# A change to a kernel

A Trainium2 kernel in Tile for eight cores. Each change is traced through the code before it is run; then its result is given, and at the end why.

## The reference

~~~python
import jax, jax.numpy as jnp
from jax import lax
import numpy as np
D_MODEL = 1024
BATCH = 1
SEQ = 1024
DEPTH = 1
CHUNK = 64
RET_HEADS = 4
RET_QK_DIM = 256
RET_V_DIM = 256
RET_QK = RET_HEADS * RET_QK_DIM
RET_V = RET_HEADS * RET_V_DIM
POOL_WINDOWS = (2, 4, 8, 16)
POOL_GROUPS = 4
POOL_GROUP_DIM = 256
POOL_WIDTH = POOL_GROUPS * POOL_GROUP_DIM
N_BRANCH = 2
IN_WIDTH = 2 * RET_QK + 2 * RET_V + POOL_WIDTH + N_BRANCH * D_MODEL
D_FF = 2816
ROPE_BASE = 10000.0
NORM_EPS = 1e-6
FFN_RES_WEIGHT = 0.5
kernel_name = "hybrid_retention_pool_macaron"
def rmsnorm(x, g):
    xf = x.astype(jnp.float32)
    y = xf * lax.rsqrt(jnp.mean(xf * xf, axis=-1, keepdims=True) + NORM_EPS)
    return (y * g.astype(jnp.float32)).astype(x.dtype)
def swiglu_ffn(x, w_in, w_out):
    gate, up = jnp.split(x @ w_in, 2, axis=-1)
    return (jax.nn.silu(gate) * up) @ w_out
def rotary(x):
    s, d = x.shape[1], x.shape[-1]
    half = d // 2
    inv_freq = ROPE_BASE ** (-jnp.arange(half, dtype=jnp.float32) / half)
    ang = jnp.arange(s, dtype=jnp.float32)[:, None] * inv_freq[None, :]
    cos = jnp.cos(ang)[None, :, None, :].astype(x.dtype)
    sin = jnp.sin(ang)[None, :, None, :].astype(x.dtype)
    x1, x2 = x[..., :half], x[..., half:]
    return jnp.concatenate([x1 * cos - x2 * sin, x1 * sin + x2 * cos], axis=-1)
def retention(q, k, v):
    b, s, h, dk = q.shape
    dv = v.shape[-1]
    nc = s // CHUNK
    log_gamma = jnp.log(1.0 - 2.0 ** (-5.0 - jnp.arange(h, dtype=jnp.float32)))
    idx = jnp.arange(CHUNK, dtype=jnp.float32)
    inner_decay = jnp.exp(log_gamma[:, None, None] * jnp.abs(idx[:, None] - idx[None, :]))
    q_decay = jnp.exp(log_gamma[None, :] * (idx[:, None] + 1.0))
    k_decay = jnp.exp(log_gamma[None, :] * (CHUNK - 1.0 - idx[:, None]))
    chunk_decay = jnp.exp(log_gamma * CHUNK)
    qc = q.reshape(b, nc, CHUNK, h, dk)
    kc = k.reshape(b, nc, CHUNK, h, dk)
    vc = v.reshape(b, nc, CHUNK, h, dv)
    scores = jnp.einsum("bnchd,bnshd->bnhcs", qc, kc) * inner_decay[None, None]
    inner = jnp.einsum("bnhcs,bnshe->bnche", scores, vc)
    def step(state, inp):
        q_i, k_i, v_i = inp
        cross = jnp.einsum("bchd,bhde->bche", q_i * q_decay[None, :, :, None], state)
        new_state = state * chunk_decay[None, :, None, None] + jnp.einsum(
            "bchd,bche->bhde", k_i * k_decay[None, :, :, None], v_i)
        return new_state, cross
    state0 = jnp.zeros((b, h, dk, dv), jnp.float32)
    xs = (qc.transpose(1, 0, 2, 3, 4), kc.transpose(1, 0, 2, 3, 4), vc.transpose(1, 0, 2, 3, 4))
    _, cross = lax.scan(step, state0, xs)
    out = inner + cross.transpose(1, 0, 2, 3, 4)
    return out.reshape(b, s, h, dv)
def multiscale_pool(p, w_group, scale):
    b, s, _ = p.shape
    pf = p.astype(jnp.float32).reshape(b, s, POOL_GROUPS, POOL_GROUP_DIM)
    cs = jnp.concatenate([jnp.zeros((b, 1, POOL_GROUPS, POOL_GROUP_DIM), jnp.float32),
                          jnp.cumsum(pf, axis=1)], axis=1)
    t = jnp.arange(s, dtype=jnp.float32)
    outs = []
    for g, w in enumerate(POOL_WINDOWS):
        cs_g = cs[:, :, g]
        shifted = jnp.pad(cs_g[:, : s + 1 - w], ((0, 0), (w - 1, 0), (0, 0)))
        count = jnp.minimum(t + 1.0, float(w))[None, :, None]
        outs.append((cs_g[:, 1:] - shifted) / count - pf[:, :, g])
    pooled = jnp.stack(outs, axis=2)
    mixed = jnp.einsum("bsgc,gcd->bsgd", pooled, w_group.astype(jnp.float32))
    return (mixed.reshape(b, s, POOL_WIDTH) * scale.astype(jnp.float32)).astype(p.dtype)
def setup_float32(seed: int = 0) -> dict:
    key = jax.random.key(0)
    ks = jax.random.split(key, 20)
    f32 = jnp.float32
    def nrm(k, shape, fan_in):
        return jax.random.normal(k, shape, f32) * (fan_in ** -0.5)
    def gain(k, shape):
        return 1.0 + 0.02 * jax.random.normal(k, shape, f32)
    return {
        "x": jax.random.normal(ks[0], (BATCH, SEQ, D_MODEL), f32),
        "norm_ffn1": gain(ks[1], (DEPTH, D_MODEL)),
        "ffn1_w_in": nrm(ks[2], (DEPTH, D_MODEL, 2 * D_FF), D_MODEL),
        "ffn1_w_out": nrm(ks[3], (DEPTH, D_FF, D_MODEL), D_FF),
        "norm_mix": gain(ks[4], (DEPTH, D_MODEL)),
        "w_in": nrm(ks[5], (DEPTH, D_MODEL, IN_WIDTH), D_MODEL),
        "gate_bias": 0.02 * jax.random.normal(ks[6], (DEPTH, N_BRANCH, D_MODEL), f32),
        "pool_w": nrm(ks[7], (DEPTH, POOL_GROUPS, POOL_GROUP_DIM, POOL_GROUP_DIM), POOL_GROUP_DIM),
        "pool_scale": gain(ks[8], (DEPTH, POOL_WIDTH)),
        "w_ret_up": nrm(ks[9], (DEPTH, RET_V, D_MODEL), RET_V),
        "w_pool_up": nrm(ks[10], (DEPTH, POOL_WIDTH, D_MODEL), POOL_WIDTH),
        "w_out": nrm(ks[11], (DEPTH, D_MODEL, D_MODEL), D_MODEL),
        "norm_ffn2": gain(ks[12], (DEPTH, D_MODEL)),
        "ffn2_w_in": nrm(ks[13], (DEPTH, D_MODEL, 2 * D_FF), D_MODEL),
        "ffn2_w_out": nrm(ks[14], (DEPTH, D_FF, D_MODEL), D_FF),
        "norm_final": gain(ks[15], (D_MODEL,)),
    }
def reference_float32(x, norm_ffn1, ffn1_w_in, ffn1_w_out, norm_mix, w_in, gate_bias, pool_w,
              pool_scale, w_ret_up, w_pool_up, w_out, norm_ffn2, ffn2_w_in, ffn2_w_out,
              norm_final):
    b, s, _ = x.shape
    split_points = [RET_QK, 2 * RET_QK, 2 * RET_QK + RET_V, 2 * RET_QK + 2 * RET_V,
                    2 * RET_QK + 2 * RET_V + POOL_WIDTH]
    h = x
    for l in range(DEPTH):
        h = h + FFN_RES_WEIGHT * swiglu_ffn(rmsnorm(h, norm_ffn1[l]), ffn1_w_in[l], ffn1_w_out[l])
        u = rmsnorm(h, norm_mix[l])
        proj = u @ w_in[l]
        q, k, v, g_ret, p, gates = jnp.split(proj, split_points, axis=-1)
        q = rotary(q.reshape(b, s, RET_HEADS, RET_QK_DIM))
        k = rotary(k.reshape(b, s, RET_HEADS, RET_QK_DIM)) * (RET_QK_DIM ** -0.5)
        v = v.reshape(b, s, RET_HEADS, RET_V_DIM)
        ret = retention(q.astype(jnp.float32), k.astype(jnp.float32), v.astype(jnp.float32))
        ret = ret * lax.rsqrt(jnp.mean(ret * ret, axis=-1, keepdims=True) + NORM_EPS)
        ret = ret.reshape(b, s, RET_V).astype(proj.dtype) * jax.nn.silu(g_ret)
        pool_out = multiscale_pool(p, pool_w[l], pool_scale[l])
        gate = jax.nn.sigmoid(gates.reshape(b, s, N_BRANCH, D_MODEL) + gate_bias[l])
        merged = gate[:, :, 0] * (ret @ w_ret_up[l]) + gate[:, :, 1] * (pool_out @ w_pool_up[l])
        h = h + merged @ w_out[l]
        h = h + FFN_RES_WEIGHT * swiglu_ffn(rmsnorm(h, norm_ffn2[l]), ffn2_w_in[l], ffn2_w_out[l])
    return rmsnorm(h, norm_final)
_drawn_inputs = setup_float32
def setup_float32(seed=0):
    import zlib
    import numpy as np
    out = dict(_drawn_inputs(seed))
    spreads = {}
    factors = {'norm_ffn1': 5.562,
     'norm_mix': 3.919,
     'gate_bias': 8.0,
     'pool_scale': 20.9,
     'norm_ffn2': 21.38,
     'norm_final': 8.187}
    for name, (base, spread) in spreads.items():
        noise = np.random.default_rng([zlib.crc32(name.encode()), seed]).standard_normal(out[name].shape)
        drawn = base * np.exp(spread * noise) if base else spread * noise
        out[name] = __import__('jax').numpy.asarray(drawn.astype(out[name].dtype))
    for name, factor in factors.items():
        out[name] = (out[name] * factor).astype(out[name].dtype)
    return out
def setup_inputs():
    return {k: jnp.asarray(v).astype(jnp.bfloat16) for k, v in setup_float32(0).items()}
def reference(**inputs):
    out = reference_float32(**{k: v.astype(jnp.float32) for k, v in inputs.items()})
    return jax.tree.map(lambda v: v.astype(jnp.bfloat16), out)
~~~

## The kernel

This version passes the check below. Parts that the changes do not touch are left out, as marked.

~~~python
import math
import ml_dtypes
import numpy as np
from concourse import bass, mybir
from concourse.libnrt import PhysicalAddress, logical_to_physical_core_id
from concourse.replica_groups import get_dma_mask_from_physical
BF = mybir.dt.bfloat16
F32 = mybir.dt.float32
ACT = mybir.ActivationFunctionType
ALU = mybir.AluOpType
ENG = mybir.EngineType
D = 1024
T = 256
P = 128
FF = 2816
FH = FF // 2
NJ = FH // P
KD = D // P
EPS = 1e-6
# ... lines 20 to 33 left out
def _tables():
# ... lines 35 to 41 left out
    for r in range(8):
# ... lines 43 to 65 left out
        for g in range(2):
            win = (2, 4, 8, 16)[2 * w + g]
            def band(j_pos, i_pos):
                ig = 256 * t + i_pos
                cnt = np.minimum(ig + 1.0, float(win))
                v = np.where((j_pos <= i_pos) & (j_pos > i_pos - win), 1.0 / cnt, 0.0)
# ... lines 72 to 78 left out
def kernel(tc, ins, outs):
# ... lines 80 to 86 left out
    ident_d = nc.inline_tensor(np.eye(P).astype(ml_dtypes.bfloat16), name="c_ident")
    V, S, PE, G = nc.vector, nc.scalar, nc.tensor, nc.gpsimd
    with (
        tc.tile_pool(name="wts", bufs=1) as wp,
        tc.tile_pool(name="cst", bufs=1) as cp,
        tc.tile_pool(name="per", bufs=1) as pp,
        tc.tile_pool(name="wrk", bufs=2) as kp,
        tc.tile_pool(name="ps", bufs=1, space=bass.MemoryType.PSUM) as psp,
        tc.tile_pool(name="dr", bufs=1, space=bass.MemoryType.DRAM) as dp,
        tc.manual_schedule(engines={ENG.PE, ENG.SP, ENG.Activation, ENG.DVE, ENG.Pool}),
    ):
        def acc():
            return psp.tile([P, 512], F32, name="acc", tag="acc", bufs=6)
        def trp():
            return psp.tile([P, 8, P], BF, name="trp", tag="trp", bufs=2)
        rx = {}
        for nm, shape in (
            ("f1_0", [P, D]), ("f1_1", [P, D]),
            ("st0", [P, D]), ("st1", [P, D]), ("st2", [P, D]),
            ("ph", [P, 512]),
            ("pl", [P, 4, T]), ("rt", [P, 4, T]),
# ... lines 108 to 114 stand in the diff
        pid_sp = nc.sync.partition_id()
        wsp = nc.sync.snap(pid_sp % 2)
# ... lines 117 to 122 stand in the diff
        vrow = lambda nm, pat, **k: ins[nm][:].rearrange(pat, **k)
        G.dma_start(out=vec0[:], in_=vrow("norm_ffn1", "o (c p) -> (o c) p", p=P))
        G.dma_start(out=vec[8:16], in_=vrow("norm_mix", "o (c p) -> (o c) p", p=P))
        G.dma_start(out=vec[16:24], in_=vrow("norm_ffn2", "o (c p) -> (o c) p", p=P))
        G.dma_start(out=vec[24:32], in_=vrow("gate_bias", "o b (c p) -> (o b c) p", p=P))
        G.dma_start(out=vec[32:36], in_=vrow("pool_scale", "o (c p) -> (o c) p", p=P))
        marker = cp.tile([1, 2], F32, name="marker")
        def mark():
            return G.memset(marker[:], 0.0)
        def after(load, trigger):
            tc.add_manual_dep(
                load.ins, trigger.ins.name,
                mybir.DependencyInfo(mybir.DependencyClass.Sync, mybir.DependencyReason.DATA),
                reason="the exchange goes first",
            )
        w1g = {}
        w2t = []
        def load_w1(name, gi, tag, halves=(0, 1)):
            src = ins[name][0].rearrange("(c p) f -> p c f", p=P)
            js = W1_GROUPS[gi]
            n = len(js) * P
            if halves[0] == 0:
                w1g[gi] = wp.tile([P, 2, KD, n], BF, name=f"w1_{gi}", tag=tag)
            t = w1g[gi]
            dmas = []
            for half in halves:
                off = wsp * FH + (half * FF + js[0] * P)
                dmas.append(nc.sync.dma_start(out=t[:, half], in_=src[:, :, bass.ds(off, n)]))
            return dmas[0]
        def load_ffn_out(name, parts=((0, 0, 6), (1, 0, 5))):
            src = ins[name][0].rearrange("(c p) d -> p c d", p=P)
            dmas = []
# ... lines 155 to 161 stand in the diff
        def load_sec(nm, sec, tag):
            t = wp.tile([P, KD, 512], BF, name="ws_" + nm, tag=tag)
            dma = nc.sync.dma_start(
                out=t[:].unsqueeze(2), in_=wis[:, :, bass.ds(wsp + sec, 1), :]
            )
            wsec[nm] = t
            return dma
        wup = {}
        def load_up(nm, key, tag):
            t = wp.tile([P, 2, 4, 512], BF, name="wu_" + nm, tag=tag)
            src = ins[key][0].rearrange("(h c p) e -> p h c e", h=2, p=P)
            dma = nc.sync.dma_start(out=t[:, 0:1], in_=src[:, bass.ds(wsp, 1)])
            nc.sync.dma_start(out=t[:, 1:2], in_=src[:, bass.ds(wsp * (-1) + 1, 1)])
            wup[nm] = t
            return dma
        for gi in range(5):
            load_w1("ffn1_w_in", gi, f"A{gi}")
        w2s = ins["ffn1_w_out"][0].rearrange("(c p) d -> p c d", p=P)
        for gi in range(2):
            w2t.append(wp.tile([P, (6, 5)[gi], D], BF, name=f"w2_{gi}", tag=f"w2_{gi}"))
        for n in range(2):
            for gi, (a, b) in enumerate(((0, 6), (6, 11))):
                cs = slice(n * 512, (n + 1) * 512)
                nc.sync.dma_start(out=w2t[gi][:, :, cs], in_=w2s[:, a:b, cs])
        load_sec("v", 4, "Bv")
        tabs = cp.tile([P, 2, 2, 2, T], BF, name="tabs")
        masks = cp.tile([P, 2, 384], BF, name="masks")
        pb = cp.tile([P, 2, 400], BF, name="pb")
        coef = cp.tile([P, 8], F32, name="coef")
        def load_tables(pairs):
            for dst, src in pairs:
                letters = " ".join("abcdefg"[: len(dst.shape)])
                nc.sync.dma_start(
                    out=dst[:],
                    in_=src[bass.ds(pid_sp, 1)].rearrange(f"o {letters} -> (o a) {letters[2:]}"),
                )
        gfin = cp.tile([P, D], BF, name="gfin")
        ones = cp.tile([P, P], BF, name="ones")
        V.memset(ones[:], 1.0)
        negh = cp.tile([P, 4], F32, name="negh")
        V.memset(negh[:], -0.5)
        inv256 = cp.tile([P, 1], BF, name="inv256")
# ... lines 204 to 210 stand in the diff
            replica_groups=GROUPS,
            shared_outs=[t[:] for t in rx.values()],
            sems=NSEM,
        ) as cc:
            sems = list(cc.sems)
            nxt = [0]
            def route(arm, dst_logical):
                ph = logical_to_physical_core_id(dst_logical, arm.node_id_4)
                pa = PhysicalAddress.from_phys(ph)
                return pa, get_dma_mask_from_physical(arm.pa.phys, ph)
            def take_sem():
                nxt[0] += 1
                return sems[nxt[0] - 1]
            def pair_send(dst, src):
                sem = take_sem()
                for arm in tc.SwitchCoreId([ENG.Pool], n=128):
                    pa, mask = route(arm, arm.logical ^ 1)
                    cc.remote_dma(
                        dst, src, remote_sem=sem, pid=pa.pnc, routing_id=pa.rid,
                        dma_engine_mask=mask,
                    )
                cc.wait_inc(sem, 16, acquire=[dst], expected_ns=0)
            gT = cp.tile([P, 40], F32, name="gT")
            hbias = cp.tile([P, 8], F32, name="hbias")
            def new_ss():
                return kp.tile([P, 4], F32, name="ss", tag="ss", bufs=4)
            def square(h, n, ss):
                junk = kp.tile([P, 512], BF, name="junk", tag="b16", bufs=4)
                S.activation(
                    junk[:], h[:, n * 512:(n + 1) * 512], ACT.Square,
                    scale=1.0 / 32.0, accum_out=ss[:, n:n + 1],
                )
            def square_v(src, init, dst):
                junk = kp.tile([P, 512], BF, name="junk", tag="b16", bufs=4)
                n = src.shape[1]
                V.tensor_tensor_reduce(
                    junk[:, 0:n], src, src, 1.0 / 1024.0, init, ALU.mult, ALU.add, dst
                )
            def inv_pow(ss):
                G.tensor_tensor(ss[:, 3:4], ss[:, 2:3], negh[:, 0:1], ALU.pow)
            def scale(h, ss):
                un = kp.tile([P, D], BF, name="un", tag="un", bufs=1)
                V.tensor_scalar(un[:, 0:512], h[:, 0:512], ss[:, 3:4], None, ALU.mult)
                S.activation(un[:, 512:1024], h[:, 512:1024], ACT.Copy, scale=ss[:, 3:4])
                return un
            def norm_T(un, b, goff, uT, nact=3):
                bs = slice(b * P, (b + 1) * P)
                for q in range(2):
                    pt = trp()
                    for c in range(4):
                        PE.transpose(pt[:, c, :], un[:, (q * 4 + c) * P:(q * 4 + c + 1) * P], ident[:])
                    if q == 0:
                        V.tensor_tensor(
                            uT[:, 0:4, bs], pt[:, 0:4, :],
                            gT[:, goff:goff + 4].unsqueeze(2).to_broadcast([P, 4, P]), ALU.mult,
                        )
                    else:
                        for c in range(nact):
                            S.activation(uT[:, 4 + c, bs], pt[:, c, :], ACT.Copy,
                                         scale=gT[:, goff + 4 + c:goff + 5 + c])
                        for c in range(nact, 4):
                            V.tensor_scalar(uT[:, 4 + c, bs], pt[:, c, :], gT[:, goff + 4 + c:goff + 5 + c],
                                            None, ALU.mult)
            def ffn_half(ps, uT, j, half, t0, n):
                gi = next(i for i, g in enumerate(W1_GROUPS) if j in g)
                jo = (j - W1_GROUPS[gi][0]) * P
                for k in range(KD):
                    PE.matmul(
                        ps[:, half * 256:half * 256 + n],
                        lhsT=w1g[gi][:, half, k, jo:jo + P],
# ... lines 281 to 283 left out
            def ffn_act(ps, actT, j, t0, n):
                sg = kp.tile([P, 256], BF, name="sg", tag="sg", bufs=2)
                S.activation(sg[:, 0:n], ps[:, 0:n], ACT.Silu)
                V.tensor_tensor(actT[:, j, t0:t0 + n], sg[:, 0:n], ps[:, 256:256 + n], ALU.mult)
# ... lines 288 to 293 left out
            def out_mm(lhs, rhs, nk, b, n, ps=None, ks=None):
                bs = slice(b * P, (b + 1) * P)
                ns = slice(n * 512, (n + 1) * 512)
                ps = ps or acc()
                for k in ks or range(nk):
                    PE.matmul(ps[:], lhsT=lhs[:, k, bs], rhs=rhs(k, ns), start=k == 0, stop=k == nk - 1)
                return ps
            def out_evac(ps, n, b, res, hl, sb, whole=False):
                ns = slice(n * 512, (n + 1) * 512)
                copy = S.copy(sb[:, ns], ps[:])
                V.scalar_tensor_tensor(hl[:, ns], ps[:], 0.5, res[:, ns], ALU.mult, ALU.add)
                if not whole:
                    pair_send(rx[f"f1_{b}"][:, ns], sb[:, ns])
                elif n == 1:
                    pair_send(rx[f"f1_{b}"][:], sb[:])
                return copy
            def combine_a(hl, b, ss):
                for n in range(2):
                    ns = slice(n * 512, (n + 1) * 512)
                    V.scalar_tensor_tensor(hl[:, ns], rx[f"f1_{b}"][:, ns], 0.5, hl[:, ns], ALU.mult, ALU.add)
                    square(hl, n, ss)
            def combine(hl, b, n, ss):
                ns = slice(n * 512, (n + 1) * 512)
                V.scalar_tensor_tensor(hl[:, ns], rx[f"f1_{b}"][:, ns], 0.5, hl[:, ns], ALU.mult, ALU.add)
                if n == 0:
                    square(hl, 0, ss)
                else:
                    V.tensor_scalar(ss[:, 1:2], ss[:, 0:1], EPS, None, ALU.add)
                    square_v(hl[:, ns], ss[:, 1:2], ss[:, 2:3])
                    inv_pow(ss)
            def sendbuf():
                return kp.tile([P, D], BF, name="sb", tag="sb", bufs=2)
            w2k = lambda k, ns: w2t[0][:, k, ns] if k < 6 else w2t[1][:, k - 6, ns]
            wps = acc()
            def warm_up(n):
                for i in range(n):
                    PE.matmul(wps[:], lhsT=warm[:, 0:P], rhs=warm[:], start=True, stop=True)
            warm_up(6)
            xss = [new_ss(), new_ss()]
            uT1 = pp.tile([P, KD, T], BF, name="uT1", tag="uT", bufs=2)
            vt = trp()
            PE.transpose(vt[:, 0, 0:8], vec0[:], ident[0:8, 0:8])
            warm_up(2)
            for b in range(2):
                square(xin[:, b], 0, xss[b])
                square_v(xin[:, b, 512:1024], EPS, xss[b][:, 1:2])
                if b == 0:
                    V.tensor_tensor(xss[b][:, 2:3], xss[b][:, 0:1], xss[b][:, 1:2], ALU.add)
# ... lines 342 to 349 stand in the diff
                pts = []
# ... lines 351 to 357 stand in the diff
                        uT1[:, c:c + n, bs], pt[:, i:i + n, :],
                        gT[:, c:c + n].unsqueeze(2).to_broadcast([P, n, P]), ALU.mult,
                    )
                evac(pts[0], 0, 0, 1)
                evac(pts[0], 1, 1, 2)
                for i in range(3):
                    S.activation(uT1[:, 3 + i, bs], pts[1][:, i, :], ACT.Copy, scale=gT[:, 3 + i:4 + i])
                evac(pts[2], 0, 6, 2)
            dg = diag_x(0)
            V.tensor_tensor(xss[1][:, 2:3], xss[1][:, 0:1], xss[1][:, 1:2], ALU.add)
            inv_pow(xss[1])
            norm_x(0, dg)
            dg = diag_x(1)
            warm_up(1)
            actT = pp.tile([P, NJ, T], BF, name="actT1", tag="actT", bufs=1)
            pss = [acc(), acc()]
            ffn_half(pss[0], uT1, 0, 0, 0, P)
            norm_x(1, dg)
            ffn_half(pss[1], uT1, 1, 0, 0, P)
            for j in range(2):
# ... lines 378 to 382 left out
            PE.transpose(vt[:, 0, 0:36], vec[0:36, :], ident[0:36, 0:36])
            V.tensor_copy(gT[:, 8:36], vt[:, 0, 8:36])
            V.tensor_scalar(hbias[:], vt[:, 0, 24:32], 0.5, None, ALU.mult)
            ffn_in(uT1, actT, range(7, 11), 0, P)
            h1 = [pp.tile([P, D], F32, name=f"h1_{b}", tag=f"h{b}", bufs=1) for b in range(2)]
            uT2 = pp.tile([P, KD, T], BF, name="uT2", tag="uT", bufs=2)
            qT = pp.tile([P, 4, T], BF, name="qT")
            kT = pp.tile([P, 4, T], BF, name="kT", tag="ta")
            vtok = [pp.tile([P, 512], BF, name=f"vtok{b}") for b in range(2)]
            ptok = [pp.tile([P, 512], BF, name=f"ptok{b}") for b in range(2)]
            sb = sendbuf()
            out_evac(out_mm(actT, w2k, NJ, 0, 0), 0, 0, xin[:, 0], h1[0], sb)
            ffn_in(uT1, actT, range(7, 9), P, P)
            out_evac(out_mm(actT, w2k, NJ, 0, 1), 1, 0, xin[:, 0], h1[0], sb)
            after(load_sec("p", 8, "Bp"), mark())
            load_sec("k", 2, "Bk")
            load_tables(((tabs, tabs_d),))
            ss = new_ss()
            combine(h1[0], 0, 0, ss)
            ffn_in(uT1, actT, range(9, 11), P, P)
            combine(h1[0], 0, 1, ss)
            un = scale(h1[0], ss)
            sb = sendbuf()
            out_evac(out_mm(actT, w2k, NJ, 1, 0), 0, 1, xin[:, 1], h1[1], sb)
            ps = out_mm(actT, w2k, NJ, 1, 1, ks=range(0, 5))
            norm_T(un, 0, 8, uT2)
            out_evac(out_mm(actT, w2k, NJ, 1, 1, ps=ps, ks=range(5, NJ)), 1, 1, xin[:, 1], h1[1], sb)
            after(load_sec("q", 0, "Bq"), mark())
            load_tables(((pb, pb_d), (masks, masks_d), (coef, coef_d)))
            load_sec("g", 6, "Bg")
            poolw = pp.tile([P, 4, T], BF, name="poolw", tag="xth")
            nc.sync.dma_start(
                out=poolw[:], in_=ins["pool_w"][0].rearrange("g (c p) e -> p (g c) e", p=P)
            )
            load_sec("a", 10, "A0")
            def rope_mm(nm, b, ps=None, cs=range(4)):
                bs = slice(b * P, (b + 1) * P)
                ps = ps or acc()
                for c in cs:
                    for k in range(KD):
                        PE.matmul(
# ... lines 424 to 427 left out
            def rope(ps, which, dst, b):
                bs = slice(b * P, (b + 1) * P)
                pv = ps[:].rearrange("p (h f t) -> p h f t", h=2, f=2)
                A = kp.tile([P, 2, 2, P], F32, name="ropeA", tag="f32t", bufs=3)
                B = kp.tile([P, 2, 2, P], F32, name="ropeB", tag="f32t", bufs=3)
                cb = tabs[:, which, 0, :, bs].unsqueeze(2).to_broadcast([P, 2, 2, P])
                sbn = tabs[:, which, 1, :, bs].unsqueeze(2).to_broadcast([P, 2, 2, P])
                V.tensor_tensor(A[:], pv, cb, ALU.mult)
                V.tensor_tensor(B[:], pv, sbn, ALU.mult)
                dv = dst[:, :, bs].rearrange("p (h f) t -> p h f t", f=2)
                V.tensor_tensor(dv[:, :, 0], A[:, :, 0], B[:, :, 1], ALU.subtract)
                V.tensor_tensor(dv[:, :, 1], A[:, :, 1], B[:, :, 0], ALU.add)
            def tok_mm(nm, b, ps=None, ks=range(KD)):
                bs = slice(b * P, (b + 1) * P)
# ... lines 442 to 446 left out
            def k_tok(b):
                pt = trp()
# ... lines 449 to 458 left out
            un = scale(h1[1], ss)
# ... lines 460 to 467 left out
            st_sem, ph_sem = take_sem(), take_sem()
            S.copy(ptok[1][:], tok_mm("p", 1)[:])
            for arm in tc.SwitchCoreId([ENG.Pool], n=128):
                base, r = arm.logical - arm.logical % 8, arm.logical % 8
                pa, mask = route(arm, base + (r + 2) % 8)
                cc.remote_dma(
                    rx["ph"][:], ptok[1][:], remote_sem=ph_sem, pid=pa.pnc,
                    routing_id=pa.rid, dma_engine_mask=mask,
# ... lines 476 to 488 left out
            for arm in tc.SwitchCoreId([ENG.Pool], n=128):
                base, r = arm.logical - arm.logical % 8, arm.logical % 8
                cnt = 0
                for d in range(3):
                    pa, mask = route(arm, base + (r + 2 * (d + 1)) % 8)
                    cc.remote_dma(
                        rx[f"st{d}"][:], stv, remote_sem=st_sem, pid=pa.pnc,
                        routing_id=pa.rid, dma_engine_mask=mask,
# ... lines 497 to 501 left out
            cc.wait_inc(st_sem, cnt, acquire=[rx[f"st{d}"][:] for d in range(3)], expected_ns=0)
# ... lines 503 to 505 left out
            for arm in tc.SwitchCoreId([ENG.Pool], n=128):
                base, r = arm.logical - arm.logical % 8, arm.logical % 8
                src_ph = logical_to_physical_core_id(base + (r - 2) % 8, arm.node_id_4)
                cnt = bin(get_dma_mask_from_physical(src_ph, arm.pa.phys)).count("1")
                cc.wait_inc(ph_sem, cnt, acquire=[rx["ph"][:]])
# ... lines 511 to 540 left out
            for g in range(2):
                ps = acc()
                for c in range(2):
                    cs = slice(g * 256 + c * P, g * 256 + (c + 1) * P)
# ... lines 545 to 603 left out
            for h in range(2):
# ... lines 605 to 616 left out
                V.tensor_tensor(
                    rg[:], ps[:].rearrange("p (a b) -> p a b", a=2), sgT[:, h * 2:h * 2 + 2, :], ALU.mult
                )
                sqs.append(sq)
                rgs.append(rg)
            gates((0, 1), 0)
            p2 = trp()[:].rearrange("p a b -> p (a b)").bitcast(F32)
            for h in range(2):
                for b in range(2):
                    for e in range(2):
                        PE.matmul(p2[:, h * 2 + b:h * 2 + b + 1], lhsT=sqs[h][:, e * T + b * P:e * T + (b + 1) * P],
                                  rhs=inv256[:], start=e == 0, stop=e == 1)
            rss = kp.tile([P, 8], F32, name="rss")
            V.tensor_scalar(rss[:, 0:4], p2[:, 0:4], EPS, None, ALU.add)
            G.tensor_tensor(rss[:, 4:8], rss[:, 0:4], negh[:], ALU.pow)
            diag = kp.tile([P, 4, P], BF, name="diag", tag="b16", bufs=4)
            for c in range(4):
                V.tensor_scalar(diag[:, c, :], ident[:], rss[:, 4 + c:5 + c], None, ALU.mult)
# ... lines 635 to 637 left out
            PE.matmul(rb[:], lhsT=ones[:], rhs=diag[:].rearrange("p a b -> p (a b)"), start=True, stop=True)
            for h in range(2):
                V.tensor_tensor(
                    retT[:, h * 2:h * 2 + 2, :], rgs[h][:],
                    rb[:, h * T:(h + 1) * T].unsqueeze(1).to_broadcast([P, 2, T]), ALU.mult,
                )
            pair_send(rx["rt"][:], retT[:])
            mT = pp.tile([P, 4, T], BF, name="mT", tag="ta")
            h2 = h1
            def up(ps, ci, c2, b, br, nm, loc, ks):
                bs = slice(b * P, (b + 1) * P)
                c = c2 * 2 + ci
                o = ci * 256 + br * P
                for k in ks:
                    src = loc if k < 4 else rx[nm]
                    PE.matmul(
                        ps[:, o:o + P], lhsT=wup[nm][:, k // 4, k % 4, c * P:(c + 1) * P],
                        rhs=src[:, k % 4, bs], start=k == 0, stop=k == 7,
# ... lines 656 to 658 left out
            def merge(ps, c2, b):
                bs = slice(b * P, (b + 1) * P)
                mt = kp.tile([P, 2, 2, P], BF, name="mt", tag="b16", bufs=4)
                V.scalar_tensor_tensor(
                    mt[:], th[:, c2 * 2:c2 * 2 + 2, :, bs], 1.0,
                    ps[:].rearrange("p (a b t) -> p a b t", a=2, b=2), ALU.add, ALU.mult,
                )
                V.tensor_tensor(mT[:, c2 * 2:c2 * 2 + 2, bs], mt[:, :, 0], mt[:, :, 1], ALU.add)
            w1g.clear()
            w1_tags = ["Bk", "Bv", "Bp", "Bq", "Bg"]
            after(load_w1("ffn2_w_in", 0, w1_tags[0]), mark())
# ... lines 670 to 680 left out
            for c2 in range(2):
                rt_part(0, c2, 0, range(4, 8))
                rt_part(0, c2, 1, range(8))
                merge(ups[0, c2], c2, 0)
            gates((2,), 1)
            wok = lambda k, ns: wo[:, k, ns]
            sb = sendbuf()
            for n in range(2):
                out_evac(out_mm(mT, wok, 4, 0, n), n, 0, h1[0], h2[0], sb, True)
            after(load_w1("ffn2_w_in", 2, w1_tags[2]), mark())
            load_w1("ffn2_w_in", 3, w1_tags[3])
            load_w1("ffn2_w_in", 4, w1_tags[4], (0,))
            load_ffn_out("ffn2_w_out", ((1, 4, 5),))
            pl_part(1)
            ss = new_ss()
            combine_a(h2[0], 0, ss)
            gates((3,), 1)
            for c2 in range(2):
                for ci in range(2):
                    rt_part(1, c2, ci, range(8))
                merge(ups[1, c2], c2, 1)
# ... lines 702 to 708 stand in the diff
            sb = sendbuf()
            for n in range(2):
                out_mm(mT, wok, 4, 1, n, ps=pss[n], ks=(2, 3))
# ... lines 712 to 718 stand in the diff
            for n in range(2):
                combine(h2[1], 1, n, ss)
            ffn_in(uT3, actT2, range(2, 4), 0, P)
# ... lines 722 to 760 stand in the diff
                sq(h3[b][:, cs])
                V.tensor_tensor(hg[:, c0 % 512:c0 % 512 + n], h3[b][:, cs], gfin[:, cs], ALU.mult)
            def sq_act(dst):
                def f(src):
                    n = src.shape[1]
# ... lines 766 to 780 stand in the diff
            for n in range(2):
# ... lines 782 to 821 stand in the diff
~~~

## The check

Each version is built for the chip and then run in the instruction-level simulator with its race detector on. The run must end, and the outputs must be finite and agree with the reference within bounds. A version can fail by a data race, a semaphore race, a deadlock, NaN or inf, wrong values, a read of memory that it has not written, or a refusal by the build. The simulator fills memory that was never written with NaN and refuses most reads of bytes that still belong to an earlier tile. Tile gives a tile its slot at its first write; tiles of one tag take their slots in the order in which the code first writes them, while other ready work may be reordered; a deadlock over slots is found when the kernel is built.

## Change 1, to the kernel above

~~~diff
--- before.py
+++ after.py
@@ -108,7 +108,8 @@
         ):
             rx[nm] = pp.tile(shape, BF, name="rx_" + nm)
         rx["fin0"] = dp.tile([3, P, 2, 512], BF, name="rx_fin0")
-        rx["fin1"] = pp.tile([P, 2, 3, 2, 256], BF, name="rx_fin1")
+        rx["near"] = pp.tile([P, 3, 516], BF, name="rx_near")
+        rx["far"] = pp.tile([P, 4, 516], BF, name="rx_far")
         xin = pp.tile([P, 2, D], BF, name="xin", tag="xth")
         xsrc = ins["x"][0].rearrange("(b p) d -> p b d", p=P)
         nc.sync.dma_start(out=xin[:, 0], in_=xsrc[:, 0])
@@ -117,6 +118,8 @@
         ident = cp.tile([P, P], BF, name="ident")
         S.dma_start(out=xin[:, 1], in_=xsrc[:, 1])
         S.dma_start(out=ident[:], in_=ident_d[:])
+        pid_v = V.partition_id()
+        wv = V.snap(pid_v % 2)
         vec0 = cp.tile([8, P], BF, name="vec0")
         vec = cp.tile([40, P], BF, name="vec")
         V.memset(vec[0:8], 0.0)
@@ -155,7 +158,11 @@
             for gi, a, b in parts:
                 if a == 0:
                     w2t[gi:gi + 1] = [wp.tile([P, (6, 5)[gi], D], BF, name=f"w2_{gi}", tag=f"w2_{gi}")]
-                dmas.append(nc.sync.dma_start(out=w2t[gi][:, a:b], in_=src[:, gi * 6 + a:gi * 6 + b]))
+                for n, off in enumerate((wsp * (-512) + 512, wsp * 512)):
+                    dmas.append(nc.sync.dma_start(
+                        out=w2t[gi][:, a:b, n * 512:(n + 1) * 512],
+                        in_=src[:, gi * 6 + a:gi * 6 + b, bass.ds(off, 512)],
+                    ))
             return dmas[0]
         wsec = {}
         wis = ins["w_in"][0].rearrange("(c p) (s e) -> p c s e", p=P, e=512)
@@ -204,7 +211,8 @@
         warm = cp.tile([P, 512], BF, name="warm")
         V.memset(warm[:], 0.0)
         V.memset(inv256[:], 1.0 / 256.0)
-        V.memset(rx["fin1"][:], 0.0)
+        V.memset(rx["near"][:], 0.0)
+        V.memset(rx["far"][:], 0.0)
         S.activation(cp.tile([1, 1], BF, name="tabl")[:], warm[0:1, 0:1], ACT.Silu)
         NSEM = 20
         with tc.collective(
@@ -342,8 +350,8 @@
                     inv_pow(xss[b])
                     V.tensor_copy(gT[:, 0:8], vt[:, 0, 0:8])
             def diag_x(b):
-                dg = kp.tile([P, P], BF, name="dg", tag="dg", bufs=2)
-                V.tensor_scalar(dg[:], ident[:], xss[b][:, 3:4], None, ALU.mult)
+                dg = kp.tile([P, 512], BF, name="dg", tag="b16", bufs=4)[:, 0:P]
+                V.tensor_scalar(dg, ident[:], xss[b][:, 3:4], None, ALU.mult)
                 return dg
             def norm_x(b, dg):
                 bs = slice(b * P, (b + 1) * P)
@@ -351,7 +359,7 @@
                 for cs in ((0, 1, 2), (3, 4, 5), (6, 7)):
                     pt = acc()[:].rearrange("p (a b) -> p a b", a=4)
                     for i, c in enumerate(cs):
-                        PE.matmul(pt[:, i, :], lhsT=xin[:, b, c * P:(c + 1) * P], rhs=dg[:], start=True, stop=True)
+                        PE.matmul(pt[:, i, :], lhsT=xin[:, b, c * P:(c + 1) * P], rhs=dg, start=True, stop=True)
                     pts.append(pt)
                 def evac(pt, i, c, n):
                     V.tensor_tensor(
@@ -702,7 +710,7 @@
                 if c2 == 0:
                     V.scalar_tensor_tensor(ss[:, 2:3], ss[:, 0:1], EPS, ss[:, 1:2], ALU.add, ALU.add)
                     inv_pow(ss)
-                    un = scale(h2[0], ss)
+            un = scale(h2[0], ss)
             pss = [out_mm(mT, wok, 4, 1, n, ks=(0, 1)) for n in range(2)]
             uT3 = pp.tile([P, KD, T], BF, name="uT3", tag="uT", bufs=2)
             norm_T(un, 0, 16, uT3)
@@ -712,7 +720,11 @@
                 out_evac(pss[n], n, 1, h1[1], h2[1], sb, True)
             after(load_w1("ffn2_w_in", 4, w1_tags[4], (1,)), mark())
             load_ffn_out("ffn2_w_out", ((0, 0, 6),))
-            nc.sync.dma_start(out=gfin[:], in_=ins["norm_final"][:].partition_broadcast(P))
+            for n, off in enumerate((wsp * (-512) + 512, wsp * 512)):
+                nc.sync.dma_start(
+                    out=gfin[:, n * 512:(n + 1) * 512],
+                    in_=ins["norm_final"][bass.ds(off, 512)].partition_broadcast(P),
+                )
             actT2 = pp.tile([P, NJ, T], BF, name="actT2", tag="actT", bufs=1)
             ffn_in(uT3, actT2, range(0, 2), 0, P)
             ss = new_ss()
@@ -722,39 +734,32 @@
             un = scale(h2[1], ss)
             ffn_in(uT3, actT2, range(4, 7), 0, P)
             norm_T(un, 1, 16, uT3)
+            h3 = [pp.tile([P, D], F32, name="h3_0", tag="xth"), pp.tile([P, 512], F32, name="h3_1", tag="ta")]
+            V.tensor_copy(h3[0][:, 0:512], h2[0][:, bass.ds(wv * (-512) + 512, 512)])
+            V.tensor_copy(h3[0][:, 512:1024], h2[0][:, bass.ds(wv * 512, 512)])
+            V.tensor_copy(h3[1][:], h2[1][:, bass.ds(wv * 512, 512)])
             ffn_in(uT3, actT2, range(7, NJ), 0, P)
-            h3 = h1
-            fin = [pp.tile([P, 2, 512], BF, name=f"fin{b}", tag=f"tb{b}") for b in range(2)]
+            fin = pp.tile([P, 2, 512], BF, name="fin", tag="tb0")
             ov = out[0].rearrange("(t b p) d -> b p t d", p=P, b=2)
             ob = out[0].rearrange("(t b p) d -> b t p d", p=P, b=2)
-            def fin_send(b, parts, local=None):
-                fsems = [take_sem() for p in parts]
+            def fin_send(src, dst, acq):
+                sem = take_sem()
                 for arm in tc.SwitchCoreId([ENG.Pool], n=128):
                     base, r = arm.logical - arm.logical % 8, arm.logical % 8
-                    for sem, (src, dst, acq) in zip(fsems, parts):
-                        if r >= 2:
-                            pa, mask = route(arm, base)
-                            cc.remote_dma(
-                                dst((r >> 1) - 1, r & 1), src(r & 1), remote_sem=sem, pid=pa.pnc,
-                                routing_id=pa.rid, dma_engine_mask=mask, local_sem=local,
-                            )
-                        elif r == 0:
-                            cnt = 0
-                            for c in range(2, 8):
-                                sp = logical_to_physical_core_id(base + c, arm.node_id_4)
-                                cnt += bin(get_dma_mask_from_physical(sp, arm.pa.phys)).count("1")
-                            cc.wait_inc(sem, cnt, acquire=[acq])
-                if local is not None:
-                    m = mark()
-                    for arm in tc.SwitchCoreId([ENG.Pool], n=128):
-                        base, r = arm.logical - arm.logical % 8, arm.logical % 8
-                        if r >= 2:
-                            pa, mask = route(arm, base)
-                            cc.wait_inc(
-                                local, len(parts) * bin(mask).count("1"), acquire_for_writing=[fin[b][:]],
-                                block_collective=True,
-                            )
-                    return m
+                    if r >= 2:
+                        pa, mask = route(arm, base)
+                        cc.remote_dma(
+                            dst((r >> 1) - 1, r & 1), src, remote_sem=sem, pid=pa.pnc,
+                            routing_id=pa.rid, dma_engine_mask=mask,
+                        )
+                    elif r == 0:
+                        cc.wait_inc(sem, arrivals(arm, base, range(2, 8)), acquire=[acq])
+            def arrivals(arm, base, senders):
+                n = 0
+                for c in senders:
+                    sp = logical_to_physical_core_id(base + c, arm.node_id_4)
+                    n += bin(get_dma_mask_from_physical(sp, arm.pa.phys)).count("1")
+                return n
             def final_piece(b, c0, n, hg, sq):
                 cs = slice(c0, c0 + n)
                 V.scalar_tensor_tensor(h3[b][:, cs], rx[f"f1_{b}"][:, cs], 0.5, h3[b][:, cs], ALU.mult, ALU.add)
@@ -766,15 +771,20 @@
                     junk = kp.tile([P, 512], BF, name="junk", tag="b16", bufs=4)
                     S.activation(junk[:, 0:n], src, ACT.Square, scale=1.0 / 32.0, accum_out=dst)
                 return f
-            def final_out(b, c0, n, sb):
-                cs = slice(c0, c0 + n)
+            def final_mm(b, c0, n):
                 ps = acc()
                 for k in range(NJ):
-                    PE.matmul(ps[:, 0:n], lhsT=actT2[:, k, b * P:(b + 1) * P], rhs=w2k(k, cs),
+                    PE.matmul(ps[:, 0:n], lhsT=actT2[:, k, b * P:(b + 1) * P], rhs=w2k(k, slice(c0, c0 + n)),
                               start=k == 0, stop=k == NJ - 1)
+                return ps
+            def final_out(b, c0, n, sb, keep=True):
+                cs = slice(c0, c0 + n)
+                ps = final_mm(b, c0, n)
                 S.copy(sb[:, cs], ps[:, 0:n])
-                V.scalar_tensor_tensor(h3[b][:, cs], ps[:, 0:n], 0.5, h2[b][:, cs], ALU.mult, ALU.add)
-                pair_send(rx[f"f1_{b}"][:, cs], sb[:, cs])
+                if keep:
+                    V.scalar_tensor_tensor(h3[b][:, cs], ps[:, 0:n], 0.5, h3[b][:, cs], ALU.mult, ALU.add)
+                c1 = (c0 + 512) % 1024
+                pair_send(rx[f"f1_{b}"][:, c1:c1 + n], sb[:, cs])
             def new_hg():
                 return [kp.tile([P, 512], F32, name="hg", tag="f32t", bufs=3) for n in range(2)]
             sb = sendbuf()
@@ -782,40 +792,88 @@
                 final_out(0, n * 512, 512, sb)
             ffn_in(uT3, actT2, range(0, 4), P, P)
             ss, hg = new_ss(), new_hg()
-            final_piece(0, 0, 512, hg[0], lambda h: square_v(h, EPS, ss[:, 0:1]))
-            final_piece(0, 512, 512, hg[1], lambda h: square_v(h, ss[:, 0:1], ss[:, 2:3]))
+            final_piece(0, 512, 512, hg[1], lambda h: square_v(h, EPS, ss[:, 0:1]))
+            final_piece(0, 0, 512, hg[0], lambda h: square_v(h, ss[:, 0:1], ss[:, 2:3]))
             inv_pow(ss)
-            V.tensor_scalar(fin[0][:, 0], hg[0][:], ss[:, 3:4], None, ALU.mult)
-            S.activation(fin[0][:, 1], hg[1][:], ACT.Copy, scale=ss[:, 3:4])
-            fin_send(0, [(lambda w: fin[0][:, w, :], lambda t, w: rx["fin0"][t, :, w, :], rx["fin0"][:])])
+            V.tensor_scalar(fin[:, 0], hg[0][:], ss[:, 3:4], None, ALU.mult)
+            S.activation(fin[:, 1], hg[1][:], ACT.Copy, scale=ss[:, 3:4])
+            fin_send(fin[:, 1, :], lambda t, w: rx["fin0"][t, :, w, :], rx["fin0"][:])
             ffn_in(uT3, actT2, range(4, NJ), P, P)
+            finu = pp.tile([P, 516], BF, name="finu", tag="tb1")
+            fss = finu[:, 512:516].bitcast(F32)
+            near, far, read = take_sem(), take_sem(), take_sem()
+            def own_send(lo, hi, last):
+                for arm in tc.SwitchCoreId([ENG.Pool], n=128):
+                    base, r = arm.logical - arm.logical % 8, arm.logical % 8
+                    if r >= 1:
+                        pa, mask = route(arm, base)
+                        dst = rx["near"][:, r - 1, lo:hi] if r < 4 else rx["far"][:, r - 4, lo:hi]
+                        cc.remote_dma(
+                            dst, finu[:, lo:hi], remote_sem=near if r < 4 else far, pid=pa.pnc,
+                            routing_id=pa.rid, dma_engine_mask=mask, local_sem=read,
+                        )
+                    elif last:
+                        cc.wait_inc(near, 2 * arrivals(arm, base, range(1, 4)), acquire=[rx["near"][:]])
             sb = sendbuf()
-            ss, hg = new_ss(), new_hg()
-            final_out(1, 0, 512, sb)
-            final_out(1, 512, 256, sb)
-            st0 = nc.sync.dma_start(out=ov[0, :, 0], in_=fin[0][:].rearrange("p a c -> p (a c)"))
-            V.scalar_tensor_tensor(h3[1][:, 0:512], rx["f1_1"][:, 0:512], 0.5, h3[1][:, 0:512], ALU.mult, ALU.add)
-            V.tensor_tensor(hg[0][:], h3[1][:, 0:512], gfin[:, 0:512], ALU.mult)
-            final_out(1, 768, 256, sb)
-            after(st0, mark())
-            sq_act(ss[:, 0:1])(h3[1][:, 0:512])
+            final_out(1, 0, 512, sb, keep=False)
+            after(nc.sync.dma_start(out=ov[0, :, 0, 0:512], in_=fin[:, 1]), mark())
+            nc.sync.dma_start(out=ov[0, :, 0, 512:1024], in_=fin[:, 0])
             with tc.If(pid_sp < 1):
                 nc.sync.dma_start(out=ob[0, 1:4], in_=rx["fin0"][:].rearrange("t p a c -> t p (a c)"))
-            final_piece(1, 512, 256, hg[1], sq_act(ss[:, 1:2]))
-            V.scalar_tensor_tensor(ss[:, 0:1], ss[:, 0:1], EPS, ss[:, 1:2], ALU.add, ALU.add)
-            final_piece(1, 768, 256, hg[1], lambda h: square_v(h, ss[:, 0:1], ss[:, 2:3]))
-            inv_pow(ss)
-            parts = []
-            for q in range(2):
-                qs = slice(q * 256, (q + 1) * 256)
-                V.tensor_scalar(fin[1][:, 0, qs], hg[0][:, qs], ss[:, 3:4], None, ALU.mult)
-                S.activation(fin[1][:, 1, qs], hg[1][:, qs], ACT.Copy, scale=ss[:, 3:4])
-                parts.append((
-                    lambda w, qs=qs: fin[1][:, w, qs], lambda t, w, q=q: rx["fin1"][:, q, t, w, :], rx["fin1"][:, q],
-                ))
-            sent = fin_send(1, parts, take_sem())
-            after(nc.sync.dma_start(out=ov[1, :, 0], in_=fin[1][:].rearrange("p a c -> p (a c)")), sent)
-            oq = out[0].rearrange("(t b p) (w q c) -> b q p t w c", p=P, b=2, w=2, q=2)
-            for q in range(2):
-                for w in range(2):
-                    nc.sync.dma_start(out=oq[1, q, :, 1:4, w], in_=rx["fin1"][:, q, :, w])
+            h3o = h3[1]
+            rxo = rx["f1_1"]
+            psa = final_mm(1, 512, 256)
+            V.scalar_tensor_tensor(h3o[:, 0:256], psa[:, 0:256], 0.5, h3o[:, 0:256], ALU.mult, ALU.add)
+            psb = final_mm(1, 768, 256)
+            V.scalar_tensor_tensor(h3o[:, 0:256], rxo[:, 512:768], 0.5, h3o[:, 0:256], ALU.mult, ALU.add)
+            sq_act(fss[:, 0:1])(h3o[:, 0:256])
+            V.scalar_tensor_tensor(h3o[:, 256:512], rxo[:, 768:1024], 0.5, h3o[:, 256:512], ALU.mult, ALU.add)
+            V.tensor_tensor(finu[:, 0:256], h3o[:, 0:256], gfin[:, 512:768], ALU.mult)
+            own_send(0, 256, False)
+            V.scalar_tensor_tensor(h3o[:, 256:512], psb[:, 0:256], 0.5, h3o[:, 256:512], ALU.mult, ALU.add)
+            sq_act(fss[:, 1:2])(h3o[:, 256:512])
+            V.tensor_tensor(finu[:, 256:512], h3o[:, 256:512], gfin[:, 768:1024], ALU.mult)
+            own_send(256, 516, True)
+            sx = kp.tile([P, 16], F32, name="sx")
+            ot = wp.tile([P, 4, D], BF, name="ot", tag="A0")
+            def f32v(t, n):
+                return t[:].rearrange("p a b -> p (a b)").bitcast(F32).rearrange("p (a b) -> p a b", a=n)
+            def total(i):
+                V.scalar_tensor_tensor(
+                    sx[:, 8 + i:10 + i], sx[:, 2 * i:2 * i + 4].rearrange("p (t w) -> p t w", w=2)[:, :, 0], EPS,
+                    sx[:, 2 * i:2 * i + 4].rearrange("p (t w) -> p t w", w=2)[:, :, 1], ALU.add, ALU.add,
+                )
+                G.tensor_tensor(sx[:, 12 + i:14 + i], sx[:, 8 + i:10 + i], negh[:, 0:2], ALU.pow)
+            def norm_out(t, w, src, eng):
+                dst = ot[:, t, w * 512:(w + 1) * 512]
+                if eng is V:
+                    V.tensor_scalar(dst, src, sx[:, 12 + t:13 + t], None, ALU.mult)
+                else:
+                    S.activation(dst, src, ACT.Copy, scale=sx[:, 12 + t:13 + t])
+            V.tensor_tensor(sx[:, 0:1], fss[:, 0:1], fss[:, 1:2], ALU.add)
+            n32 = f32v(rx["near"], 3)
+            V.tensor_tensor(sx[:, 1:4], n32[:, :, 256], n32[:, :, 257], ALU.add)
+            total(0)
+            for arm in tc.SwitchCoreId([ENG.Pool], n=128):
+                base, r = arm.logical - arm.logical % 8, arm.logical % 8
+                if r == 0:
+                    cc.wait_inc(far, 2 * arrivals(arm, base, range(4, 8)), acquire=[rx["far"][:]])
+                else:
+                    pa, mask = route(arm, base)
+                    cc.wait_inc(
+                        read, 2 * bin(mask).count("1"), acquire_for_writing=[finu[:]], block_collective=True,
+                    )
+            f32 = f32v(rx["far"], 4)
+            norm_out(0, 0, finu[:, 0:512], V)
+            nc.sync.dma_start(out=ov[1, :, 0, 0:512], in_=ot[:, 0, 0:512])
+            norm_out(0, 1, rx["near"][:, 0, 0:512], V)
+            nc.sync.dma_start(out=ov[1, :, 0, 512:1024], in_=ot[:, 0, 512:1024])
+            norm_out(1, 1, rx["near"][:, 2, 0:512], S)
+            norm_out(1, 0, rx["near"][:, 1, 0:512], V)
+            nc.sync.dma_start(out=ov[1, :, 1], in_=ot[:, 1])
+            V.tensor_tensor(sx[:, 4:8], f32[:, :, 256], f32[:, :, 257], ALU.add)
+            total(2)
+            for t in (2, 3):
+                norm_out(t, 1, rx["far"][:, 2 * t - 3, 0:512], (V, S)[t - 2])
+                norm_out(t, 0, rx["far"][:, 2 * t - 4, 0:512], V)
+                nc.sync.dma_start(out=ov[1, :, t], in_=ot[:, t])
~~~

### Trace

**Step 1. Inventory, in diff order.**
- `rx["fin1"]` goes; `near` [P,3,516] and `far` [P,4,516] BF in `pp` arrive.
- `wv` is a snapped parity register on the Vector engine.
- `load_ffn_out`: each part becomes two DMAs at offsets `(1-w)*512` and `w*512`.
- Memsets of `near` and `far` replace the one of `fin1`.
- `diag_x` moves from tag `dg` to `b16`; the matmul takes `rhs=dg`.
- `un = scale(h2[0], ss)` leaves the `c2` loop.
- `gfin` is loaded in swapped halves.
- `h3` becomes two new tiles, tags `xth` and `ta`, filled by three copies; there is one `fin` (`tb0`).
- `fin_send` loses its local wait; `arrivals` is new.
- `final_mm` and `final_out(keep)` are new, with destination column `c1`.
- The tail is new: `finu` (`tb1`), semaphores `near`, `far`, `read`, `own_send`, `sx`, `ot` (tag `A0`), and output DMAs.

**Step 2. Column permutation.** For w=0 the offsets are 512 and 0. Local columns 0:512 therefore hold the partner's half and 512:1024 the own half. For w=1 the offsets are 0 and 512, with the same meaning. `gfin` uses the same pair. `h3[0]` is copied with `wv * (-512) + 512` first and `wv * 512` second, which agrees. `h3[1]` holds only `wv * 512`, the own half. The offsets stay within 0..512, so 512 columns fit in 1024.

**Step 3. Pair exchange.** Does a sent half land where the receiver adds it? `c1 = (c0 + 512) % 1024`. A sender's local 0:512 is the receiver's own half and goes to `rx[...][:, 512:1024]`; local 512:1024 goes to 0:512. For b=1 only `final_out(1, 0, 512, sb, keep=False)` sends, filling 512:1024. The tail reads exactly `rxo[:, 512:768]` and `rxo[:, 768:1024]`. Each receives weight 0.5, as does the local PSUM part. The halves meet correctly.

**Step 4. Overwriting `f1_*` while it is still read.** The first final send to `f1_0` follows, on Pool, the wait for the partner's whole b=1 message. That message needs the partner's `S.copy`, queued after the `square` instructions that wait for both `combine_a` additions. The b=1 final send follows the waits for both b=0 sends. Those need every b=0 column of `actT2`, the later ones produced on Vector after `combine(h2[1], ...)`. The earlier reads precede the writes.

**Step 5. `h3` slots.** `h3_0` is 1024*4 = 4096 bytes, equal to `xin` (2*1024*2) on `xth`. `h3_1` is 2048 bytes, equal to `kT` and `mT` on `ta`. The last `mT` read is `out_mm(mT, wok, 4, 1, n, ..., ks=(2, 3))`, earlier in PE's stream, and does not wait for `h3`. The last printed `th` read is `merge(ups[1, c2], ...)`, also earlier. No circular wait follows.

**Step 6. `dg` in `b16`.** Four junk tiles (ACT, DVE, ACT, DVE) fill slots 0..3. `diag_x(0)` takes slot 0, released by the first square. `diag_x(1)` takes slot 1. PE reads both in `norm_x`. Both sizes are 1024 bytes. The diagonals hold no slot that their own readers need.

**Step 7. Moved `scale`.** `ss[:, 3:4]` is written at c2 == 0 by `inv_pow`, and printed lines do not rebind `ss` before the scale. `norm_T(un, 0, 16, uT3)` still comes later.

**Step 8. Semaphores.** Visible takes: 4 first-FFN sends, `st` and `ph`, `rt`, two whole sends. The old tail took 2+3+1+2+1 = 9; the new one takes 2+1+1+3 = 7. The left-out ones are unchanged, so 20 still suffices.
On core 0, `near` gets two DMAs from each of cores 1..3 and is awaited at `2 * arrivals(...range(1, 4))`, the complete sum. `far` does the same for 4..7. No prefix value satisfies either wait. On a sender, `read` gets two DMAs' increments and is awaited at `2 * bin(mask).count("1")`. The Trainium skill warns against using partial counts from shared DMA semaphores; only totals are used here.

**Step 9. Cross-core cycles.** Core 0 waits for `fin0` before it sends its b=1 half to core 1. Do cores 2..7 need core 0 or 1 for `fin0`? They need only their own pair partner at that point. Core 0's `near` wait needs core 1's `own_send`, which needs core 0's b=1 send, already issued. `mark()` on Pool waits for nothing on SP. The chain ends.

**Step 10. The sums inside `finu`.** Element 512 is byte 1024, and a 516-element row is 1032 bytes, divisible by 4. `fss` is therefore two F32 columns. `near` is 1548 BF = 774 F32 = 3*258; `far` is 2064 BF = 1032 F32 = 4*258. Columns 256 and 257 are the sums. The first send covers 0:256, written by Vector. The second covers 256:516, after the second product and both ACT accumulators. Every transmitted byte has a writer. `finu` is not written after either send.

**Step 11. Statistics.** `sx[0]` is the own core, `sx[1:4]` ranks 1..3, `sx[4:8]` ranks 4..7. `total(0)` pairs 0+1 and 2+3 into 8:10, then 12:14. `total(2)` starts at 4, giving 10:12, then 14:16. Square scale 1/32 makes 1/1024. `norm_out(1,1,near[:,2])` is rank 3. For t=2 the `far` rows are 1 and 0, ranks 5 and 4; for t=3, rows 3 and 2, ranks 7 and 6. Nonzero cores read memset zeros, and EPS keeps the power finite. GpSimd touches only SBUF.

**Step 12. Outputs.** Core 0 stores `fin[:, 1]` at 0:512 and `fin[:, 0]` at 512:1024, correct for w=0. `fin0` supplies t=1..3 in true w order. The stored parts of `ot` are fully written before their stores, and the column ranges do not overlap. The extra BF rounding before normalisation is one small relative error.

**Step 13. Removed waits and space.** The old `fin[1]` local wait is replaced by `read`; b=0 had none. `ot` is 8192 bytes, the same as the `A0` section tile. Left-out lines may put another tile in `A0`, but its release cannot depend on the closing `ot` write from any printed line. Receive space grows 7224-6144 = 1080 bytes, `sx` adds a little, and `dg` returns 512. The total cannot be formed.

**Step 14. PSUM.** `psa` and `psb` are separate full-bank `acc` tiles, so Vector's read of `psa` does not meet PE's write of `psb`.

**Step 15. Weighing.** No certain or possible fault was found. The riskiest new access is core 0's read of `rx["near"]` and its embedded F32 sums, closed by `cc.wait_inc(near, 2 * arrivals(...), acquire=[rx["near"][:]])`. Residual risk lies in builder acceptance of the Vector register slices and in unseen space. The forecast is a pass.

Verdict before the run: it passes the check (chance of passing: 77 in 100).

### Result

The version produced NaN or inf.

~~~text
concourse.bass_interp.WorkerFailure: Worker process crashed during simulation: 8 (exit code 1)
Worker 8 raised bass_rust.NonfiniteError: finu_4067 has 4 nan elements, 0.01201923076923077%
~~~

## Trying a fix

The message names 4 NaN elements in `finu`, 0.01201923076923077 per cent. That makes 33280 elements, or 128*260: the second send, `own_send(256, 516, True)`, and neither the first send nor the whole 128*516 tile. `fss = finu[:, 512:516].bitcast(F32)` puts two F32 sums into four BF columns, and `remote_dma` reads them as BF. The high half of a finite F32 is a finite BF value. The low half holds arbitrary mantissa bits; where its bits 14 to 7 are all ones and a lower bit is set, it reads as NaN. The 256 low halves sent would give about one by chance, so four is plausible. Step 10 checked writers and alignment only. A repair must send the sum as finite BF values without losing its precision: a rounded part and its residual. Both `near` and `far` readers need the same form.

~~~diff
--- before.py
+++ after.py
@@ -109,6 +109,6 @@
             rx[nm] = pp.tile(shape, BF, name="rx_" + nm)
         rx["fin0"] = dp.tile([3, P, 2, 512], BF, name="rx_fin0")
-        rx["near"] = pp.tile([P, 3, 516], BF, name="rx_near")
-        rx["far"] = pp.tile([P, 4, 516], BF, name="rx_far")
+        rx["near"] = pp.tile([P, 3, 514], BF, name="rx_near")
+        rx["far"] = pp.tile([P, 4, 514], BF, name="rx_far")
         xin = pp.tile([P, 2, D], BF, name="xin", tag="xth")
         xsrc = ins["x"][0].rearrange("(b p) d -> p b d", p=P)
@@ -800,6 +800,6 @@
             fin_send(fin[:, 1, :], lambda t, w: rx["fin0"][t, :, w, :], rx["fin0"][:])
             ffn_in(uT3, actT2, range(4, NJ), P, P)
-            finu = pp.tile([P, 516], BF, name="finu", tag="tb1")
-            fss = finu[:, 512:516].bitcast(F32)
+            finu = pp.tile([P, 514], BF, name="finu", tag="tb1")
+            fss = new_ss()
             near, far, read = take_sem(), take_sem(), take_sem()
             def own_send(lo, hi, last):
@@ -834,9 +834,10 @@
             sq_act(fss[:, 1:2])(h3o[:, 256:512])
             V.tensor_tensor(finu[:, 256:512], h3o[:, 256:512], gfin[:, 768:1024], ALU.mult)
-            own_send(256, 516, True)
+            V.tensor_tensor(fss[:, 2:3], fss[:, 0:1], fss[:, 1:2], ALU.add)
+            V.tensor_copy(finu[:, 512:513], fss[:, 2:3])
+            V.tensor_tensor(finu[:, 513:514], fss[:, 2:3], finu[:, 512:513], ALU.subtract)
+            own_send(256, 514, True)
             sx = kp.tile([P, 16], F32, name="sx")
             ot = wp.tile([P, 4, D], BF, name="ot", tag="A0")
-            def f32v(t, n):
-                return t[:].rearrange("p a b -> p (a b)").bitcast(F32).rearrange("p (a b) -> p a b", a=n)
             def total(i):
                 V.scalar_tensor_tensor(
@@ -851,7 +852,6 @@
                 else:
                     S.activation(dst, src, ACT.Copy, scale=sx[:, 12 + t:13 + t])
-            V.tensor_tensor(sx[:, 0:1], fss[:, 0:1], fss[:, 1:2], ALU.add)
-            n32 = f32v(rx["near"], 3)
-            V.tensor_tensor(sx[:, 1:4], n32[:, :, 256], n32[:, :, 257], ALU.add)
+            V.tensor_copy(sx[:, 0:1], fss[:, 2:3])
+            V.tensor_tensor(sx[:, 1:4], rx["near"][:, :, 512], rx["near"][:, :, 513], ALU.add)
             total(0)
             for arm in tc.SwitchCoreId([ENG.Pool], n=128):
@@ -864,5 +864,4 @@
                         read, 2 * bin(mask).count("1"), acquire_for_writing=[finu[:]], block_collective=True,
                     )
-            f32 = f32v(rx["far"], 4)
             norm_out(0, 0, finu[:, 0:512], V)
             nc.sync.dma_start(out=ov[1, :, 0, 0:512], in_=ot[:, 0, 0:512])
@@ -872,5 +871,5 @@
             norm_out(1, 0, rx["near"][:, 1, 0:512], V)
             nc.sync.dma_start(out=ov[1, :, 1], in_=ot[:, 1])
-            V.tensor_tensor(sx[:, 4:8], f32[:, :, 256], f32[:, :, 257], ALU.add)
+            V.tensor_tensor(sx[:, 4:8], rx["far"][:, :, 512], rx["far"][:, :, 513], ALU.add)
             total(2)
             for t in (2, 3):
~~~

Every transmitted element is now a real BF number, and adding `near` or `far` columns 512 and 513 restores the sum to roughly 16 significant bits. Semaphore totals and send counts stay the same; rows shrink from 516 to 514, so receive space does not grow. `fss` takes an `ss` slot whose earlier users precede it. The main risk is a race or build fault in the new tail that the NaN hid. Chance of passing: 77 in 100.

The patched version passed the check.

The run confirms that the NaN came from the second send of `finu`; it was not run on a chip. The patch makes that read finite, because the program now sends the sum as two finite BF parts. It only quiets the check: a copy of the bytes would have delivered the two F32 sums whole, and core 0 read them back as F32. It gives up the exact fp32 sum for the other ranks and adds three Vector instructions before the last send. "A repair must send the sum as finite BF values" is too strong: declaring `finu`, `near` and `far` as F32 is another place to mend. "Step 10 checked writers and alignment only" omits its column positions and rewrites.

## Why change 1 failed

The deciding rule is the check's: outputs and transferred values must be finite, and a value is judged in the dtype of the access that reads it, not in the dtype in which it was written. A bitcast on the writer's side gives the send no such view. Before the change no statistics travelled: `fin_send` sent only bf16 results that were already normalised, so no fp32 word was read through a bf16 access.

On a chip the same-dtype DMA copies bytes (the DMA page of the Trainium skill ties casts to differing dtypes), so only the checker objects.

The trace in hindsight. Step 10 stood at the place and closed it too soon with "Every transmitted byte has a writer.", which is true but not enough. It did not ask in which dtype the send reads columns 512:516. Its last sentence, that `finu` is not written after either send, is also false as worded: columns 256:512 and the second sum are written after `own_send(0, 256, False)`. This is harmless, because that send reads only columns 0:256. Step 11 settled finiteness only for the zeroed receive tiles and the power.

Steps 4 and 9 reason from Pool or core 0 waiting at `cc.wait_inc`. By default that call executes nothing; later accesses to the `acquire=` buffers wait. Step 4's ordering on Pool is therefore unsupported, though its argument for `f1_0` also has a data path through `combine(h2[1], ...)`. For `f1_1` the Pool waits hold nothing either, but there is a data path too: the b=1 send needs `actT2` columns that Vector produces after `final_piece(0, ...)`, which reads `f1_0` and so waits for the partner's b=0 sends. Step 9's core 0 is not held before its b=1 send. Neither error concerns this failure, and the patched version leaves those exchanges as they were.

Step 15 named the receiving side as riskiest, while the sender's read failed.

To carry over. When a change packs fp32 values into a bf16 tile to share one DMA, check the dtype of every access to those bytes, the send included: the low half of an fp32 can read as a bf16 NaN in the simulator. Sending the value as a rounded bf16 part and its bf16 residual avoids it at a small loss of precision. Declaring the tile F32 and viewing the bf16 part by bitcast keeps the value whole, as long as the bf16 values are finite.
